# A change to a kernel

A Trainium2 kernel in raw Bass for eight cores. Each change is traced through the code before it is run; then its result is given, and at the end why.

## The inputs

From the reference program:

~~~python
D_MODEL = 1024
BATCH = 8
SEQ = 4096
DEPTH = 1
DA_HEADS = 4
DA_HEAD_DIM = 64
DA_V_DIM = 2 * DA_HEAD_DIM
DA_WIDTH = DA_HEADS * DA_V_DIM
QK_WIDTH = DA_HEADS * 2 * DA_HEAD_DIM
FT_GROUPS = 4
FT_GROUP_DIM = 128
FT_WIDTH = FT_GROUPS * FT_GROUP_DIM
MIX_WIDTH = DA_WIDTH + FT_WIDTH
IN_PROJ_WIDTH = 2 * QK_WIDTH + DA_WIDTH + FT_WIDTH
D_FF = 2816
CONV_WIDTH = 3
Q_BLOCK = 128
EPS = 1e-6
SUBLN_EPS = 1e-5
def setup_inputs(seed: int = 0) -> dict:
    key = jax.random.key(seed)
    ks = jax.random.split(key, 16)
    f32 = jnp.float32
    nrm = lambda k, shape, s: (jax.random.normal(k, shape, f32) * s)
    return {
        "x": jax.random.normal(ks[0], (BATCH, SEQ, D_MODEL), f32),
        "g_mix": 1.0 + nrm(ks[1], (DEPTH, D_MODEL), 0.02),
        "w_in": nrm(ks[2], (DEPTH, D_MODEL, IN_PROJ_WIDTH), D_MODEL ** -0.5),
        "lambda_q1": nrm(ks[3], (DEPTH, DA_HEAD_DIM), 0.1),
        "lambda_k1": nrm(ks[4], (DEPTH, DA_HEAD_DIM), 0.1),
        "lambda_q2": nrm(ks[5], (DEPTH, DA_HEAD_DIM), 0.1),
        "lambda_k2": nrm(ks[6], (DEPTH, DA_HEAD_DIM), 0.1),
        "g_subln": 1.0 + nrm(ks[7], (DEPTH, DA_V_DIM), 0.02),
        "w_ft": nrm(ks[8], (DEPTH, FT_GROUPS, FT_GROUP_DIM, FT_GROUP_DIM), FT_GROUP_DIM ** -0.5),
        "w_out": nrm(ks[9], (DEPTH, MIX_WIDTH, D_MODEL), MIX_WIDTH ** -0.5),
        "g_ffn": 1.0 + nrm(ks[10], (DEPTH, D_MODEL), 0.02),
        "w_up": nrm(ks[11], (DEPTH, D_MODEL, 2 * D_FF), D_MODEL ** -0.5),
        "w_conv": nrm(ks[12], (DEPTH, CONV_WIDTH, 2 * D_FF), CONV_WIDTH ** -0.5),
        "b_conv": nrm(ks[13], (DEPTH, 2 * D_FF), 0.01),
        "w_down": nrm(ks[14], (DEPTH, D_FF, D_MODEL), D_FF ** -0.5),
        "g_final": 1.0 + nrm(ks[15], (D_MODEL,), 0.02),
    }
~~~

## The kernel

This version passes the check below. Parts that the changes do not touch are left out, as marked.

~~~python
import math
from contextlib import ExitStack
import numpy as np
import concourse.bass as bass
import concourse.mybir as mybir
from concourse.bass_utils import run_bass_kernel_spmd
F32 = mybir.dt.float32
BF16 = mybir.dt.bfloat16
F16 = mybir.dt.float16
I32 = mybir.dt.int32
AF = mybir.ActivationFunctionType
ALU = mybir.AluOpType
AX = mybir.AxisListType
S_LEN = 4096
D = 1024
NT = S_LEN // 128
KC = D // 128
NH = 4
DFF = 2816
NCH = DFF // 128
EPS = 1e-6
SUBLN_EPS = 1e-5
LAMBDA_INIT = 0.8 - 0.6 * math.exp(0.0)
SLOPES = [2.0 ** (-8.0 * (h + 1) / NH) for h in range(NH)]
PI_IN = 3.1415925
FT_NORM = 1.0 / math.sqrt(4096.0 * 128.0)
def build_program():
# ... lines 28 to 30 left out
    x_d = dr("x", [S_LEN, D])
# ... lines 32 to 36 left out
    wout_d = dr("w_out", [D, D])
    gffn_d = dr("g_ffn", [D])
# ... lines 39 to 41 left out
    wdn_d = dr("w_down", [DFF, D])
    gfin_d = dr("g_final", [D])
    y_d = dr("y", [S_LEN, D], F32, "ExternalOutput")
    wup_s = nc.dram_tensor("wup_s", [NCH, 128, 2 * KC * 128], BF16).ap()
    y_s = nc.dram_tensor("y_s", [64, 128, 512], BF16).ap()
    with ExitStack() as st:
        def sb(name, shape, dt, stack=st):
            return stack.enter_context(nc.sbuf_tensor(name, shape, dt))
        def sem(name):
            return st.enter_context(nc.semaphore(name))
        mixT = sb("mixT", [128, 8, S_LEN], BF16)
        ident = sb("ident", [128, 128], BF16)
        gsub = sb("gsub", [128, 128], F32)
        wcv = sb("wcv", [128, 4, 2 * NCH], F32)
        lams = sb("lams", [128, 8], F32)
        nbias = sb("nbias", [128, 1], F32)
        pt = st.enter_context(nc.psum_tensor("pt", [128, 1024], BF16))
        pa = st.enter_context(nc.psum_tensor("pa", [128, 1024], F32))
        pb = st.enter_context(nc.psum_tensor("pb", [128, 1024], F32))
        pc = st.enter_context(nc.psum_tensor("pc", [128, 1536], F32))
# ... lines 62 to 65 left out
        with ExitStack() as phab:
            QT = sb("QT", [128, NH, S_LEN], BF16, phab)
            KT = sb("KT", [128, NH, S_LEN], BF16, phab)
            VA = sb("VA", [128, NT, NH, 129], BF16, phab)
            with ExitStack() as ph:
                NX = 3
# ... lines 72 to 79 left out
                s_x = [sem("a_x%d" % i) for i in range(NX)]
# ... lines 81 to 83 left out
                s_sq, s_var, s_ln, s_rstd, s_xn = sem("a_sq"), sem("a_var"), sem("a_ln"), sem("a_rstd"), sem("a_xn")
                s_tr, s_hT, s_proj, s_v = sem("a_tr"), sem("a_hT"), sem("a_proj"), sem("a_v")
# ... lines 86 to 94 left out
                def a_sync(e):
                    def load_x(t):
                        if t >= NX:
                            e.wait_ge(s_xn, t - NX + 1)
                        e.dma_start(out=xt[t % NX][:], in_=x_d[t * 128:(t + 1) * 128, :]).then_inc(s_x[t % NX], 16)
# ... lines 100 to 120 left out
                def a_tensor(e):
                    e.wait_ge(s_ident, 1)
                    for sp in range(NSP + 1):
                        for tt in range(4):
                            t = sp * 4 + tt
                            if sp < NSP:
# ... lines 127 to 129 left out
                                for kc in range(KC):
                                    ins = e.transpose(pt[:, kc * 128:(kc + 1) * 128], xn[t % 2][:, kc * 128:(kc + 1) * 128], ident[:])
                                ins.then_inc(s_tr, 1)
                            if sp > 0:
                                hs = (sp - 1) % 2
                                for oi in range(tt * 3, tt * 3 + 3):
# ... lines 136 to 144 left out
                                    for kc in range(KC):
                                        ins = e.matmul(pc[:, bank * 512:(bank + 1) * 512], lhsT=win_sb[:, kc, col0:col0 + 128], rhs=hT[hs][:, kc, :], start=(kc == 0), stop=(kc == KC - 1))
                                    ins.then_inc(s_proj, 1)
                            if sp < NSP:
# ... lines 149 to 154 left out
                                for kc in range(KC):
                                    ins = e.matmul(pv[:, 0:512], lhsT=hT[sp % 2][:, kc, tt * 128:(tt + 1) * 128], rhs=win_sb[:, kc, 1024:1536], start=(kc == 0), stop=(kc == KC - 1))
                                ins.then_inc(s_v, 1)
                def a_scalar(e):
# ... lines 159 to 169 left out
                    for sp in range(NSP + 1):
                        for tt in range(4):
# ... lines 172 to 179 left out
                            if sp > 0:
                                for oi in range(tt * 3, tt * 3 + 3):
                                    n = (sp - 1) * 12 + oi
                                    if on_scalar(oi):
                                        e.wait_ge(s_proj, n + 1)
                                        dst = (QT, KT)[oi // 4]
# ... lines 186 to 188 left out
                def a_vector(e):
# ... lines 190 to 202 left out
                    for sp in range(NSP + 1):
                        for tt in range(4):
# ... lines 205 to 207 left out
                            if sp > 0:
                                for oi in range(tt * 3, tt * 3 + 3):
                                    n = (sp - 1) * 12 + oi
                                    if not on_scalar(oi):
                                        e.wait_ge(s_proj, n + 1)
                                        src = pc[:, n % 3 * 512:(n % 3 + 1) * 512]
                                        cols = slice((sp - 1) * 512, sp * 512)
                                        dst = QT[:, oi % 4, cols] if oi < 4 else KT[:, oi % 4, cols] if oi < 8 else mixT[:, 4 + oi % 4, cols]
# ... lines 216 to 236 left out
            with ExitStack() as ph:
# ... lines 238 to 261 left out
                s_ot, s_ss, s_var, s_ln, s_rstd = sem("b_ot"), sem("b_ss"), sem("b_var"), sem("b_ln"), sem("b_rstd")
                s_on, s_tr, s_mix = sem("b_on"), sem("b_tr"), sem("b_mix")
# ... lines 264 to 290 left out
                def b_tensor(e):
                    def qk(si):
# ... lines 293 to 298 left out
                        for c in range(2):
                            ins = e.matmul(ps[:, c * 512:(c + 1) * 512], lhsT=KT[c * 64:(c + 1) * 64, h, kt * 128:(kt + 1) * 128], rhs=QT[c * 64:(c + 1) * 64, h, r * 512:(r + 1) * 512], start=True, stop=not inr)
                        if inr:
                            e.wait_ge(s_Bt, 4 * (h + 1))
                            for c in range(2):
                                ins = e.matmul(ps[:, c * 512:(c + 1) * 512], lhsT=ident16[:], rhs=Bt[:, a, :], start=False, stop=True)
                        ins.then_inc(s_qk, 1)
                    def av(si):
# ... lines 307 to 310 left out
                        for c in range(2):
                            for j in range(4):
# ... lines 313 to 315 left out
                                ins = e.matmul(acc_ap(idx), lhsT=Eb[:, si % 3, c, j * 128:(j + 1) * 128], rhs=VA[:, kt, h, :], start=(opens and idx % 3 == 0), stop=(closes(r, kt) and idx in (2, 5, 7)))
# ... lines 317 to 319 left out
                    def turn(m):
                        e.wait_ge(s_on, 4 * (m + 1))
                        if m >= 1:
                            e.wait_ge(s_mix, m)
                        for j in range(4):
                            ins = e.transpose(pt[:, j * 128:(j + 1) * 128], on_t[:, j, :], ident[:])
                        ins.then_inc(s_tr, 1)
# ... lines 327 to 335 left out
                def b_scalar(e):
                    e.wait_ge(s_tabD, 3)
                    for h in range(NH):
                        for q in range(2):
                            ins = e.activation(out=fpm[:, h, q, :], in_=R2f[:], func=AF.Exp, scale=SLOPES[h] * (1 if q == 0 else -1))
                    ins.then_inc(s_fpm, 1)
                    e.wait_ge(s_tabD, 3 + 3 * NH)
                    def rstd(m):
# ... lines 344 to 346 left out
                        e.activation(out=ssb[:], in_=ssb[:], func=AF.Exp, scale=-0.5).then_inc(s_rstd, 1)
                    for si, (n, h, r, kt) in enumerate(steps):
                        a = kt - 4 * r
                        ps = pa if si % 2 == 0 else pb
# ... lines 351 to 353 left out
                        e.activation(out=Eb[:, si % 3, :, :].rearrange("p c n -> p (c n)"), in_=ps[:, 0:1024], func=AF.Exp, bias=colb[:, h, a + 28:a + 29], scale=0.125).then_inc(s_exp, 1)
# ... lines 355 to 357 left out
                def b_vector(e):
# ... lines 359 to 361 left out
                    e.tensor_copy(out=ident16[:], in_=ident[:]).then_inc(s_tabD, 1)
                    for h in range(NH):
                        e.tensor_scalar(out=colb[:, h, 0:28], in0=Rcol[:, 0:28], scalar1=SLOPES[h], scalar2=None, op0=ALU.mult).then_inc(s_tabD, 1)
                        e.tensor_scalar(out=colb[:, h, 32:60], in0=Rcol[:, 32:60], scalar1=-SLOPES[h], scalar2=None, op0=ALU.mult).then_inc(s_tabD, 1)
                        e.memset(colb[:, h, 28:32], 0.0).then_inc(s_tabD, 1)
                    e.wait_ge(s_tabD, 1)
                    def bias_tables(h):
                        for a in range(4):
# ... lines 370 to 375 left out
                            e.scalar_tensor_tensor(out=Tf[:], in0=Tf[:], scalar=-1.0, in1=Tf[:], op0=ALU.mult, op1=ALU.max).then_inc(s_Tf, 1)
                            e.wait_ge(s_Tf, 4 * k + 2)
                            e.tensor_tensor(out=Tf[:], in0=Tf[:], in1=Qr[:], op=ALU.add).then_inc(s_Tf, 1)
                            e.wait_ge(s_Tf, 4 * k + 3)
                            e.tensor_scalar(out=Tf[:], in0=Tf[:], scalar1=-8.0 * SLOPES[h], scalar2=None, op0=ALU.mult).then_inc(s_Tf, 1)
# ... lines 381 to 385 left out
                    for _, r in blocks:
                        num_before.append(num_before[-1] + (16 if r > 0 else 8))
                    def combine(m):
                        h, r = blocks[m]
                        for idx in range(8):
                            e.tensor_scalar(out=num[:, idx, :], in0=oul(0, idx), scalar1=fpm[:, h, 0, idx % 4:idx % 4 + 1], scalar2=None, op0=ALU.mult).then_inc(s_num, 1)
                        if r > 0:
                            for idx in range(8):
                                e.wait_ge(s_num, num_before[m] + idx + 1)
                                e.scalar_tensor_tensor(out=num[:, idx, :], in0=oul(1, idx), scalar=fpm[:, h, 1, idx % 4:idx % 4 + 1], in1=num[:, idx, :], op0=ALU.mult, op1=ALU.add).then_inc(s_num, 1)
# ... lines 396 to 398 left out
                        for idx in range(8):
                            e.tensor_scalar(out=Pn[:, idx, :], in0=num[:, idx, 0:128], scalar1=rden[:, idx:idx + 1], scalar2=None, op0=ALU.mult).then_inc(s_nrm, 1)
                        e.wait_ge(s_nrm, 9 * (m + 1))
                        e.scalar_tensor_tensor(out=o_t[:], in0=Pn[:, 4:8, :], scalar=lams[:, 4:5], in1=Pn[:, 0:4, :], op0=ALU.mult, op1=ALU.add).then_inc(s_ot, 1)
                        e.wait_ge(s_ot, m + 1)
                        for j in range(4):
                            e.scalar_tensor_tensor(out=junkB[:, j, :], in0=o_t[:, j, :], scalar=1.0, in1=o_t[:, j, :], op0=ALU.mult, op1=ALU.mult, accum_out=ssb[:, j:j + 1]).then_inc(s_ss, 1)
                        e.wait_ge(s_ss, 4 * (m + 1))
                        e.tensor_scalar(out=ssb[:], in0=ssb[:], scalar1=1.0 / 128, scalar2=SUBLN_EPS, op0=ALU.mult, op1=ALU.add).then_inc(s_var, 1)
                    def normalize(m):
                        h, r = blocks[m]
                        e.wait_ge(s_rstd, m + 1)
                        if m >= 1:
                            e.wait_ge(s_tr, m)
                        for j in range(4):
                            e.scalar_tensor_tensor(out=on_t[:, j, :], in0=o_t[:, j, :], scalar=ssb[:, j:j + 1], in1=gsub[:], op0=ALU.mult, op1=ALU.mult).then_inc(s_on, 1)
                        e.wait_ge(s_tr, m + 1)
                        e.tensor_copy(out=mixT[:, h, r * 512:(r + 1) * 512], in_=pt[:, 0:512]).then_inc(s_mix, 1)
                    bias_tables(0)
                    e.wait_ge(s_fpm, 1)
                    for si, (n, h, r, kt) in enumerate(steps):
                        if si + 2 < len(steps) and h + 1 < NH and si + 2 == inr_steps_of[h][-1]:
                            bias_tables(h + 1)
                        if closes(r, kt):
                            g = group_of(n, r, kt)
                            t = 0 if kt == NT - 1 else 1
                            if g >= 1 and kt != NT - 1 and n >= 1:
                                e.wait_ge(s_num, num_before[n])
                            for bk in range(3):
# ... lines 428 to 432 left out
                                e.tensor_copy(out=Oul[:, t, bk, 0:w_], in_=pc[:, bk * 512:bk * 512 + w_]).then_inc(s_oev, 1)
                            if kt == NT - 1:
# ... lines 435 to 437 left out
                        elif n >= 1 and kt == 26:
                            normalize(n - 1)
                    combine(len(blocks) - 1)
                    normalize(len(blocks) - 1)
                with nc.Block(no_gpsimd_drain=True) as block:
                    block.sync(b_sync)
                    block.gpsimd(b_pool)
                    block.tensor(b_tensor)
# ... lines 446 to 451 stand in the diff
            wfs = sb("wfs", [128, 4, 128], F32, ph)
            WC = sb("WC", [128, 256], F32, ph)
            G = sb("G", [128, 4, 256], BF16, ph)
            ci = sb("ci", [128, 128], I32, ph)
            ci2 = sb("ci2", [128, 2, 128], I32, ph)
            part_i = sb("part_i", [128, 1], I32, ph)
# ... lines 458 to 473 left out
            Y2 = [sb("Y2_%d" % i, [128, YC, 512], BF16, ph) for i in range(4)]
            SC128 = 2.0 * PI_IN / 128.0
            SC64 = 2.0 * PI_IN / 64.0
            SC4096 = 2.0 * PI_IN / 4096.0
            s_iota, s_prep, s_sin, s_wfs = sem("d_iota"), sem("d_prep"), sem("d_sin"), sem("d_wfs")
            s_gm, s_G, s_T2, s_phs, s_ph, s_MB = sem("d_gm"), sem("d_G"), sem("d_T2"), sem("d_phs"), sem("d_ph"), sem("d_MB")
            s_z, s_zev, s_y, s_yev = sem("d_z"), sem("d_zev"), sem("d_y"), sem("d_yev")
# ... lines 481 to 487 stand in the diff
                for b in range(NB1):
                    e.wait_ge(s_yev, b + 1)
                    e.dma_start(out=y_s[b, :, :], in_=Yb[b % 4][:]).then_inc(s_yst[b % 4], 16)
                for i in range(4):
                    e.wait_ge(s_yst[i], 16 * NB1 // 4)
                src = y_s.rearrange("b (r k) c -> r b k c", r=2)
                for q in range(NQ):
                    if q >= 4:
# ... lines 496 to 510 stand in the diff
                for g in range(4):
                    for ri in range(2):
                        c0 = g * 256 + ri * 128
                        ins = e.matmul(pa[:, c0:c0 + 128], lhsT=WC[:, ri * 128:(ri + 1) * 128], rhs=wfs[:, g, :], start=True, stop=True)
                ins.then_inc(s_gm, 1)
                e.wait_ge(s_G, 1)
                def step_z(b):
                    ps = pa[:, (b % 2) * 512:(b % 2 + 1) * 512]
                    if b >= 2:
                        e.wait_ge(s_zev, b - 1)
                    for g in range(4):
                        for ri in range(2):
                            ins = e.matmul(ps[ri * 64:(ri + 1) * 64, g * 128:(g + 1) * 128], lhsT=mixT[:, 4 + g, b:S_LEN:64], rhs=G[:, g, ri * 128:(ri + 1) * 128], start=(g == 0), stop=(g == 3))
                    ins.then_inc(s_z, 1)
                def step_y(b):
                    ps = pb[:, (b % 2) * 512:(b % 2 + 1) * 512]
# ... lines 527 to 531 left out
                    e.matmul(ps, lhsT=MB[:, b, :], rhs=Zb[b % 4][:], start=True, stop=True).then_inc(s_y, 1)
# ... lines 533 to 538 left out
                for q in range(NQ):
                    e.wait_ge(s_y2[q % 4], 32 * (q // 4 + 1))
                    for g in range(4):
                        m = 4 * q + g
                        ps = pc[:, (m % 3) * 512:(m % 3 + 1) * 512]
                        if m >= 3:
                            e.wait_ge(s_fA if (m - 3) % 2 == 0 else s_fD, (m - 3) // 2 + 1)
                        for k in range(YC):
                            ins = e.matmul(ps[:, k * 64:(k + 1) * 64], lhsT=Y2[q % 4][:, k, g * 128:(g + 1) * 128], rhs=T2[:], start=(k == 0), stop=(k == YC - 1))
# ... lines 548 to 554 stand in the diff
                    e.activation(out=WC[:, half * 128:(half + 1) * 128], in_=ci2[:, half, :], func=AF.Sin, scale=SC128, bias=nbias[:, 0:1]).then_inc(s_sin, 1)
                for c in range(4):
                    e.wait_ge(s_ph, c + 1)
                    e.activation(out=MB[:, c * 16:(c + 1) * 16, :], in_=PH[c % 2][:], func=AF.Sin, scale=SC4096, bias=nbias[:, 0:1]).then_inc(s_MB, 1)
                    if c == 0:
                        e.wait_ge(s_T2, 1)
                        e.activation(out=T2[:], in_=t2_i[:], func=AF.Sin, scale=SC64, bias=nbias[:, 0:1]).then_inc(s_T2, 1)
                for b in range(NB1):
                    e.wait_ge(s_y, b + 1)
                    if b >= 4:
                        e.wait_ge(s_yst[b % 4], 16 * (b // 4))
# ... lines 566 to 572 stand in the diff
                e.wait_ge(s_prep, 1)
                e.tensor_scalar(out=ci[:], in0=ci[:], scalar1=pcol[:, 0:1], scalar2=None, op0=ALU.mult).then_inc(s_prep, 1)
                e.wait_ge(s_prep, 2)
                e.tensor_single_scalar(out=ci2[:, 0, :], in_=ci[:], scalar=96, op=ALU.add).then_inc(s_prep, 1)
                e.tensor_single_scalar(out=row_i[:], in_=row_i[:], scalar=4095, op=ALU.bitwise_and).then_inc(s_prep, 1)
# ... lines 578 to 585 left out
                e.tensor_scalar(out=offc[:, 0:1], in0=ricol[:], scalar1=-1024.0, scalar2=3072.0, op0=ALU.mult, op1=ALU.add).then_inc(s_phs, 1)
                e.tensor_scalar(out=offc[:, 1:2], in0=ricol[:], scalar1=3072.0, scalar2=None, op0=ALU.mult).then_inc(s_phs, 1)
                e.tensor_scalar(out=offc[:, 2:3], in0=ricol[:], scalar1=-16.0, scalar2=48.0, op0=ALU.mult, op1=ALU.add).then_inc(s_phs, 1)
                e.tensor_copy(out=p64[:], in_=p64_i[:]).then_inc(s_phs, 1)
                e.wait_ge(s_phs, 8)
                e.tensor_scalar(out=offt[:, 0:64], in0=kp[:, 0:64], scalar1=0.0, scalar2=offc[:, 0:1], op0=ALU.mult, op1=ALU.add).then_inc(s_phs, 1)
                e.tensor_scalar(out=offt[:, 64:128], in0=kp[:, 64:128], scalar1=0.0, scalar2=offc[:, 1:2], op0=ALU.mult, op1=ALU.add).then_inc(s_phs, 1)
                e.tensor_scalar(out=t2_i[:], in0=t2_i[:], scalar1=p64[:, 0:1], scalar2=offc[:, 2:3], op0=ALU.mult, op1=ALU.add).then_inc(s_phs, 1)
# ... lines 594 to 596 left out
                e.tensor_scalar(out=G[:].rearrange("p g n -> p (g n)"), in0=pa[:], scalar1=FT_NORM, scalar2=None, op0=ALU.mult).then_inc(s_G, 1)
                for c in range(4):
                    if c >= 2:
                        e.wait_ge(s_MB, c - 1)
                    for i in range(16):
                        b = c * 16 + i
                        e.scalar_tensor_tensor(out=PH[c % 2][:, i, :], in0=kp[:], scalar=row[:, b:b + 1], in1=offt[:], op0=ALU.mult, op1=ALU.add).then_inc(s_phs, 1)
                    e.wait_ge(s_phs, 11 + 16 * (c + 1))
                    e.tensor_single_scalar(out=PH[c % 2][:], in_=PH[c % 2][:], scalar=4095, op=ALU.bitwise_and).then_inc(s_ph, 1)
                for b in range(NB1):
                    e.wait_ge(s_z, b + 1)
                    if b >= 4:
                        e.wait_ge(s_y, b - 3)
# ... lines 610 to 616 stand in the diff
                block.tensor(d_tensor)
# ... lines 618 to 793 stand in the diff
                    if g >= 4:
                        e.wait_ge(s_yn, g - 3)
                    e.activation(out=junkF[:], in_=x1[:, g % NX1, :], func=AF.Square, accum_out=ssE[:, j:j + 1]).then_inc(s_sqE, 1)
                    e.wait_ge(s_varE, g + 1)
                    e.activation(out=ssE[:, j:j + 1], in_=ssE[:, j:j + 1], func=AF.Ln).then_inc(s_lnE, 1)
                    e.wait_ge(s_lnE, g + 1)
# ... lines 800 to 888 stand in the diff
                block.tensor(f_tensor)
                block.scalar(f_scalar)
                block.vector(f_vector)
    return nc
def kernel(**inputs):
# ... lines 894 to 907 left out
    res = run_bass_kernel_spmd(nc, in_maps, core_ids=list(range(B)))
    return np.stack([np.asarray(r["y"], dtype=np.float32) for r in res.results], axis=0)
~~~

## The check

Each version is built for the chip and then run in the instruction-level simulator with its race detector on. The run must end, and the outputs must be finite and agree with the reference within bounds. A version can fail by a data race, a semaphore race, a deadlock, NaN or inf, wrong values, a read of memory that it has not written, or a refusal by the build. The simulator fills memory that was never written with NaN and refuses most reads of bytes that still belong to an earlier tile.

## Change 1, to the kernel above

~~~diff
--- before.py
+++ after.py
@@ -446,6 +446,10 @@
                     block.scalar(b_scalar)
                     block.vector(b_vector)
         Wdn = sb("Wdn", [128, NCH, D], BF16)
+        Wout = sb("Wout", [128, KC, D], BF16)
+        gfin = sb("gfin", [128, D], F32)
+        gffn = sb("gffn", [128, D], F32)
+        s_wd, s_wo, s_gf = sem("f_wd"), sem("f_wo"), sem("f_gf")
         with ExitStack() as ph:
             NB1 = 64
             YC = 8
@@ -481,7 +485,6 @@
             s_yst = [sem("d_yst%d" % i) for i in range(4)]
             s_y2 = [sem("d_y2_%d" % i) for i in range(4)]
             s_f, s_fA, s_fD = sem("d_f"), sem("d_fA"), sem("d_fD")
-            s_wd = sem("d_wd")
             NQ = 64 // YC
             def d_sync(e):
                 e.dma_start(out=wfs[:], in_=wft_d.rearrange("g c d -> c g d")).then_inc(s_wfs, 16)
@@ -496,15 +499,16 @@
                         e.wait_ge(s_f, 4 * (q - 3))
                     for ro in range(2):
                         e.dma_start(out=Y2[q % 4][ro * 64:(ro + 1) * 64, :, :], in_=src[ro, :, q * YC:(q + 1) * YC, :]).then_inc(s_y2[q % 4], 16)
-                e.wait_ge(s_wd, 16 * NCH)
+                e.dma_start(out=gfin[:], in_=gfin_d.partition_broadcast(128)).then_inc(s_gf, 16)
+                e.dma_start(out=gffn[:], in_=gffn_d.partition_broadcast(128)).then_inc(s_gf, 16)
             def d_pool(e):
                 e.iota(ci[:], pattern=[[1, 128]], base=0, channel_multiplier=0)
                 e.iota(part_i[:], pattern=[[0, 1]], base=0, channel_multiplier=1)
                 e.iota(row_i[:], pattern=[[1, NB1]], base=0, channel_multiplier=64)
                 e.iota(kp_i[:], pattern=[[0, 2], [1, 64]], base=0, channel_multiplier=0)
                 e.iota(t2_i[:], pattern=[[1, 64]], base=0, channel_multiplier=0).then_inc(s_iota, 1)
-                for i in range(NCH):
-                    e.dma_start(out=Wdn[:, i, :], in_=wdn_d[i * 128:(i + 1) * 128, :]).then_inc(s_wd, 16)
+                for c in range(4):
+                    e.dma_start(out=Wout[:, 2 * c:2 * c + 2, :], in_=wout_d[c * 256:(c + 1) * 256, :].rearrange("(k p) n -> p k n", p=128)).then_inc(s_wo, 16)
             def d_tensor(e):
                 e.wait_ge(s_sin, 2)
                 e.wait_ge(s_wfs, 16)
@@ -548,7 +552,9 @@
                         ins.then_inc(s_f, 1)
             def out_cols(m):
                 q, g = divmod(m, 4)
-                return mixT[:, 4 + g, :].rearrange("p (kb kq) -> p kq kb", kq=64)[:, q * YC:(q + 1) * YC, :]
+                return mixT[:, 4 + g, :].rearrange("p (kb kq) -> p kb kq", kq=64)[:, :, q * YC:(q + 1) * YC]
+            def out_sums(m):
+                return pc[:, (m % 3) * 512:(m % 3 + 1) * 512].rearrange("p (k n) -> p n k", k=YC)
             def d_scalar(e):
                 for half in range(2):
                     e.wait_ge(s_prep, 5 + half)
@@ -566,7 +572,7 @@
                     e.activation(out=Yb[b % 4][:], in_=pb[:, (b % 2) * 512:(b % 2 + 1) * 512], func=AF.Copy).then_inc(s_yev, 1)
                 for m in range(0, 4 * NQ, 2):
                     e.wait_ge(s_f, m + 1)
-                    e.activation(out=out_cols(m), in_=pc[:, (m % 3) * 512:(m % 3 + 1) * 512].rearrange("p (k n) -> p k n", k=YC), func=AF.Copy).then_inc(s_fA, 1)
+                    e.activation(out=out_cols(m), in_=out_sums(m), func=AF.Copy).then_inc(s_fA, 1)
             def d_vector(e):
                 e.wait_ge(s_iota, 1)
                 e.tensor_copy(out=pcol[:], in_=part_i[:]).then_inc(s_prep, 1)
@@ -610,7 +616,7 @@
                     e.tensor_copy(out=Zb[b % 4][:], in_=pa[:, (b % 2) * 512:(b % 2 + 1) * 512]).then_inc(s_zev, 1)
                 for m in range(1, 4 * NQ, 2):
                     e.wait_ge(s_f, m + 1)
-                    e.tensor_copy(out=out_cols(m), in_=pc[:, (m % 3) * 512:(m % 3 + 1) * 512].rearrange("p (k n) -> p k n", k=YC)).then_inc(s_fD, 1)
+                    e.tensor_copy(out=out_cols(m), in_=out_sums(m)).then_inc(s_fD, 1)
             with nc.Block(no_gpsimd_drain=True) as block:
                 block.sync(d_sync)
                 block.gpsimd(d_pool)
@@ -618,176 +624,158 @@
                 block.scalar(d_scalar)
                 block.vector(d_vector)
         with ExitStack() as ph:
-            NX1 = 5
-            Wout = sb("Wout", [128, KC, D], BF16, ph)
-            gfin = sb("gfin", [128, D], F32, ph)
-            gffn = sb("gffn", [128, D], F32, ph)
+            NX1 = 7
+            NB = 8
+            HU = 2 * NCH
             x1 = sb("x1", [128, NX1, D], F32, ph)
             xn2 = [sb("xn2_%d" % i, [128, D], BF16, ph) for i in range(2)]
-            h2T = sb("h2T", [128, KC, 514], BF16, ph)
             aT = sb("aT", [128, NCH, 512], BF16, ph)
             wup = [sb("wup%d" % i, [128, 2, KC, 128], BF16, ph) for i in range(3)]
-            tgv = [sb("tgv%d" % i, [128, 2, 256], F32, ph) for i in range(3)]
+            tgv = [sb("tgv%d" % i, [128, 2, 2, 256], F32, ph) for i in range(3)]
             junkF = sb("junkF", [128, D], BF16, ph)
             ssE = sb("ssE", [128, 4], F32, ph)
             ssF = sb("ssF", [128, 8], F32, ph)
-            hr = sb("hr", [128, KC, 8], BF16, ph)
-            s_gf = sem("f_gf")
-            s_wo = [sem("f_wo0"), sem("f_wo1")]
-            s_woD, s_woA = sem("f_woD"), sem("f_woA")
             s_x = [sem("f_xin%d" % i) for i in range(NX1)]
             s_y = [sem("f_y%d" % i) for i in range(NX1)]
             s_wup = [sem("f_wup%d" % i) for i in range(3)]
             s_outp, s_x1, s_sq, s_var, s_ln, s_rstd, s_xn = (sem("f_" + n) for n in ("outp", "x1", "sq", "var", "ln", "rstd", "xn"))
-            s_tr, s_h2T, s_halo = sem("f_tr"), sem("f_h2T"), sem("f_halo")
+            s_tr, s_h2T, s_edge = sem("f_tr"), sem("f_h2T"), sem("f_edge")
             s_up, s_ctr, s_cnv, s_silu, s_aT = sem("f_up"), sem("f_ctr"), sem("f_cnv"), sem("f_silu"), sem("f_aT")
             s_down, s_res, s_sqE, s_varE, s_lnE, s_rstdE, s_yn = (sem("f_" + n) for n in ("down", "res", "sqE", "varE", "lnE", "rstdE", "yn"))
-            fronts = [("tile", g) for g in range(4)] + [("halo", 0)] + [("tile", g) for g in range(4, NT)]
-            f_of = {g: k for k, (what, g) in enumerate(fronts) if what == "tile"}
-            F_HALO = 4
-            NB = 8
-            units = [(b, i, half) for b in range(NB) for i in range(NCH) for half in range(2)]
-            def front_tokens(k):
-                what, g = fronts[k]
-                if what == "halo":
-                    return slice(512, 512 + 7 * 512, 512), 7, x1[0:7, 4, :], 4
-                return slice(g * 128, (g + 1) * 128), 128, x1[:, g % NX1, :], g % NX1
-            def x1_uses(k):
-                slot = front_tokens(k)[3]
-                return sum(front_tokens(q)[3] == slot for q in range(k + 1))
+            HEAD = 5
+            up_buf = (pc, pa, pb)
+            def fronts_of(b):
+                return list(range(4 * b + HEAD, min(4 * b + HEAD + 4, NT)))
+            def banks(q):
+                return up_buf[q % 3][:, 0:1024].rearrange("p (h n) -> p h n", h=2)
             def f_sync(e):
                 def load_wup(n):
                     if n >= 3:
-                        e.wait_ge(s_up, 4 * (n - 2))
+                        e.wait_ge(s_up, 2 * (n - 2))
                     e.dma_start(out=wup[n % 3][:].rearrange("p a k c -> p (a k c)"), in_=wup_s[n % NCH, :, :]).then_inc(s_wup[n % 3], 16)
-                def load_x(k):
-                    tok, _, dst, slot = front_tokens(k)
-                    if k < 2:
-                        e.wait_ge(s_woD if k == 0 else s_woA, 4)
-                    elif k == f_of[4]:
-                        e.wait_ge(s_xn, F_HALO + 1)
-                    elif k > f_of[4]:
-                        g = fronts[k][1]
-                        e.wait_ge(s_y[slot], 16 * (g // NX1))
-                    e.dma_start(out=dst, in_=x_d[tok, :]).then_inc(s_x[slot], 16)
+                def load_x(T):
+                    if T >= NX1:
+                        e.wait_ge(s_y[T % NX1], 16 * (T // NX1))
+                    e.dma_start(out=x1[:, T % NX1, :], in_=x_d[T * 128:(T + 1) * 128, :]).then_inc(s_x[T % NX1], 16)
                 def store_y(g):
                     e.wait_ge(s_yn, g + 1)
                     e.dma_start(out=y_d[g * 128:(g + 1) * 128, :], in_=x1[:, g % NX1, :]).then_inc(s_y[g % NX1], 16)
-                e.dma_start(out=gfin[:], in_=gfin_d.partition_broadcast(128)).then_inc(s_gf, 16)
-                e.dma_start(out=gffn[:], in_=gffn_d.partition_broadcast(128)).then_inc(s_gf, 16)
-                for kc in range(0, KC, 2):
-                    if kc >= 2:
-                        e.wait_ge(s_woD, kc // 2)
-                    e.dma_start(out=x1[:, 0, :], in_=wout_d[kc * 128:(kc + 1) * 128, :]).then_inc(s_wo[0], 16)
-                for k in range(5):
-                    load_x(k)
+                for T in range(HEAD):
+                    load_x(T)
                 e.wait_ge(s_wupc, 16 * 2 * KC)
                 load_wup(0)
                 load_wup(1)
                 for b in range(NB):
+                    fr = fronts_of(b)
+                    for T in fr[0:2]:
+                        load_x(T)
                     for i in range(NCH):
                         n = b * NCH + i
                         if n + 2 < NB * NCH:
                             load_wup(n + 2)
                     for j in range(4):
-                        if b < NB - 1:
-                            load_x(f_of[4 * b + 4 + j])
                         store_y(4 * b + j)
+                        if j + 2 < len(fr):
+                            load_x(fr[j + 2])
                 for slot in range(NX1):
                     e.wait_ge(s_y[slot], 16 * len(range(slot, NT, NX1)))
             def f_pool(e):
-                for kc in range(1, KC, 2):
-                    if kc >= 3:
-                        e.wait_ge(s_woA, kc // 2)
-                    e.dma_start(out=x1[:, 1, :], in_=wout_d[kc * 128:(kc + 1) * 128, :]).then_inc(s_wo[1], 16)
-                for u, (b, i, half) in enumerate(units):
+                for i in range(NCH):
+                    e.dma_start(out=Wdn[:, i, :], in_=wdn_d[i * 128:(i + 1) * 128, :]).then_inc(s_wd, 16)
+                for u in range(NB * NCH):
+                    b, i = divmod(u, NCH)
                     if i == 0 and b >= 1:
-                        e.wait_ge(s_down, 8 * (b - 1) + 4 * (half + 1))
+                        e.wait_ge(s_down, 8 * b)
                     e.wait_ge(s_silu, u + 1)
                     e.wait_ge(s_cnv, 4 * (u + 1))
-                    e.tensor_tensor(out=aT[:, i, half * 256:half * 256 + 256], in0=tgv[u % 3][:, 0, :], in1=tgv[u % 3][:, 1, :], op=ALU.mult).then_inc(s_aT, 1)
+                    e.tensor_tensor(out=aT[:, i, :], in0=tgv[u % 3][:, 0, :, :].rearrange("p h n -> p (h n)"), in1=tgv[u % 3][:, 1, :, :].rearrange("p h n -> p (h n)"), op=ALU.mult).then_inc(s_aT, 1)
             def f_tensor(e):
-                def out_proj(k):
-                    tok, n, _, _ = front_tokens(k)
-                    pp = pa if k % 2 == 0 else pb
-                    if k >= 2:
-                        e.wait_ge(s_x1, k - 1)
-                    if k >= 5:
-                        b = fronts[k][1] // 4 - 1
-                        e.wait_ge(s_cnv, 4 * 2 * NCH * (b + 1))
+                def out_proj(T):
+                    pp = pa if T % 2 == 0 else pb
+                    if T >= 2:
+                        e.wait_ge(s_x1, T - 1)
                     for half in range(2):
                         for kc in range(KC):
-                            ins = e.matmul(pp[0:n, half * 512:(half + 1) * 512], lhsT=mixT[:, kc, tok], rhs=Wout[:, kc, half * 512:(half + 1) * 512], start=(kc == 0), stop=(kc == KC - 1))
+                            ins = e.matmul(pp[:, half * 512:(half + 1) * 512], lhsT=mixT[:, kc, T * 128:(T + 1) * 128], rhs=Wout[:, kc, half * 512:(half + 1) * 512], start=(kc == 0), stop=(kc == KC - 1))
                     ins.then_inc(s_outp, 1)
-                def turn(k):
-                    n = front_tokens(k)[1]
-                    e.wait_ge(s_xn, k + 1)
-                    if k >= 1:
-                        e.wait_ge(s_h2T, k)
+                def turn(T):
+                    e.wait_ge(s_xn, T + 1)
+                    if T >= 1:
+                        e.wait_ge(s_h2T, T)
                     for kc in range(KC):
-                        ins = e.transpose(pt[:, kc * 128:kc * 128 + n], xn2[k % 2][0:n, kc * 128:(kc + 1) * 128], ident[0:n, 0:n])
+                        ins = e.transpose(pt[:, kc * 128:(kc + 1) * 128], xn2[T % 2][:, kc * 128:(kc + 1) * 128], ident[:])
                     ins.then_inc(s_tr, 1)
-                e.wait_ge(s_woD, 4)
-                e.wait_ge(s_woA, 4)
-                for k in range(5):
-                    out_proj(k)
-                    turn(k)
+                def up(b, i, gv):
+                    q = 2 * i + gv
+                    n = b * HU + q
+                    if q >= 3:
+                        e.wait_ge(s_cnv, 2 * (n - 2))
+                    pp = banks(q)
+                    ck = b * NCH + i
+                    for half in range(2):
+                        if i == 0 and gv == 0:
+                            e.wait_ge(s_h2T, 4 * b + 3 if half == 0 else min(4 * b + 5, NT))
+                        lo, hi = b * 512 + half * 256 - 1, b * 512 + half * 256 + 257
+                        o = 0
+                        if lo < 0:
+                            lo, o = 0, 1
+                        hi = min(hi, S_LEN)
+                        for kc in range(KC):
+                            ins = e.matmul(pp[:, half, o:o + hi - lo], lhsT=wup[ck % 3][:, gv, kc, :], rhs=mixT[:, kc, lo:hi], start=(kc == 0), stop=(kc == KC - 1))
+                    ins.then_inc(s_up, 1)
+                def down(g):
+                    b, j = divmod(g, 4)
+                    if g >= 1:
+                        e.wait_ge(s_res, g)
+                    for half in range(2):
+                        for i in range(NCH):
+                            if j == 0 and half == 0:
+                                e.wait_ge(s_aT, b * NCH + i + 1)
+                            ins = e.matmul(pc[:, half * 512:(half + 1) * 512], lhsT=aT[:, i, j * 128:(j + 1) * 128], rhs=Wdn[:, i, half * 512:(half + 1) * 512], start=(i == 0), stop=(i == NCH - 1))
+                        ins.then_inc(s_down, 1)
+                e.wait_ge(s_wo, 64)
+                for T in range(HEAD):
+                    out_proj(T)
+                    if T >= 1:
+                        turn(T - 1)
+                turn(HEAD - 1)
                 for b in range(NB):
+                    e.wait_ge(s_x1, min(4 * b + HEAD, NT))
+                    if b >= 1:
+                        e.wait_ge(s_res, 4 * b)
+                    e.wait_ge(s_edge, 3 if b < NB - 1 else 6)
                     for i in range(NCH):
-                        n = b * NCH + i
-                        for half in range(2):
-                            u = 2 * n + half
-                            pp = pa if u % 2 == 0 else pb
-                            if i == 0 and half == 0:
-                                e.wait_ge(s_h2T, 4 * b + 5)
-                                e.wait_ge(s_halo, 2 * b + 2)
-                                e.wait_ge(s_x1, 4 * b + 5)
-                            if half == 0:
-                                e.wait_ge(s_wup[n % 3], 16 * (n // 3 + 1))
-                            for gv in range(2):
-                                if u >= 2:
-                                    e.wait_ge(s_cnv, 4 * (u - 2) + 2 * gv + 2)
-                                for kc in range(KC):
-                                    ins = e.matmul(pp[:, gv * 512:gv * 512 + 258], lhsT=wup[n % 3][:, gv, kc, :], rhs=h2T[:, kc, half * 256:half * 256 + 258], start=(kc == 0), stop=(kc == KC - 1))
-                                ins.then_inc(s_up, 1)
+                        e.wait_ge(s_wup[(b * NCH + i) % 3], 16 * ((b * NCH + i) // 3 + 1))
+                        for gv in range(2):
+                            up(b, i, gv)
+                    fr = fronts_of(b)
+                    if fr:
+                        e.wait_ge(s_cnv, 2 * (HU * (b + 1) - 2))
+                        out_proj(fr[0])
+                    e.wait_ge(s_wd, 16 * NCH)
+                    e.wait_ge(s_cnv, 2 * (HU * (b + 1) - 1))
                     for j in range(4):
-                        g = 4 * b + j
-                        e.wait_ge(s_aT, 2 * NCH * b + 2 * NCH - (1 if j < 2 else 0))
-                        for half in range(2):
-                            if g >= 1 and half == 0:
-                                e.wait_ge(s_res, g)
-                            for i in range(NCH):
-                                ins = e.matmul(pc[:, half * 512:(half + 1) * 512], lhsT=aT[:, i, j * 128:(j + 1) * 128], rhs=Wdn[:, i, half * 512:(half + 1) * 512], start=(i == 0), stop=(i == NCH - 1))
-                            ins.then_inc(s_down, 1)
-                        if b < NB - 1:
-                            k = f_of[g + 4]
-                            out_proj(k)
-                            if j >= 1:
-                                turn(k - 1)
-                    if b < NB - 1:
-                        turn(f_of[4 * b + 7])
+                        down(4 * b + j)
+                        if j == 0:
+                            e.wait_ge(s_cnv, 2 * HU * (b + 1))
+                        if j + 1 < len(fr):
+                            out_proj(fr[j + 1])
+                        if j < len(fr):
+                            turn(fr[j])
             def f_scalar(e):
-                def square(k):
-                    n, src = front_tokens(k)[1:3]
-                    e.wait_ge(s_x1, k + 1)
-                    if k >= 2:
-                        e.wait_ge(s_tr, k - 1)
-                    c = k % 8
-                    e.activation(out=xn2[k % 2][0:n, :], in_=src, func=AF.Square, accum_out=ssF[0:n, c:c + 1]).then_inc(s_sq, 1)
-                    e.wait_ge(s_var, k + 1)
-                    e.activation(out=ssF[0:n, c:c + 1], in_=ssF[0:n, c:c + 1], func=AF.Ln).then_inc(s_ln, 1)
-                    e.wait_ge(s_ln, k + 1)
-                    e.activation(out=ssF[0:n, c:c + 1], in_=ssF[0:n, c:c + 1], func=AF.Exp, scale=-0.5).then_inc(s_rstd, 1)
-                def transposed(k):
-                    n = front_tokens(k)[1]
-                    e.wait_ge(s_tr, k + 1)
-                    what, g = fronts[k]
-                    dst = hr[:, :, 0:7] if what == "halo" else h2T[:, :, 1 + g % 4 * 128:1 + g % 4 * 128 + 128]
-                    if k >= 5:
-                        b = g // 4
-                        e.wait_ge(s_up, 4 * NCH * b)
-                        e.wait_ge(s_halo, 2 * b + 2)
-                    e.activation(out=dst, in_=pt[:].rearrange("p (k m) -> p k m", k=KC)[:, :, 0:n], func=AF.Copy).then_inc(s_h2T, 1)
+                def square(T):
+                    e.wait_ge(s_x1, T + 1)
+                    if T >= 2:
+                        e.wait_ge(s_tr, T - 1)
+                    c = T % 8
+                    e.activation(out=xn2[T % 2][:], in_=x1[:, T % NX1, :], func=AF.Square, accum_out=ssF[:, c:c + 1]).then_inc(s_sq, 1)
+                    e.wait_ge(s_var, T + 1)
+                    e.activation(out=ssF[:, c:c + 1], in_=ssF[:, c:c + 1], func=AF.Ln).then_inc(s_ln, 1)
+                    e.wait_ge(s_ln, T + 1)
+                    e.activation(out=ssF[:, c:c + 1], in_=ssF[:, c:c + 1], func=AF.Exp, scale=-0.5).then_inc(s_rstd, 1)
+                def transposed(T):
+                    e.wait_ge(s_tr, T + 1)
+                    e.activation(out=mixT[:, :, T * 128:(T + 1) * 128], in_=pt[:].rearrange("p (k m) -> p k m", k=KC), func=AF.Copy).then_inc(s_h2T, 1)
                 def final_rstd(g):
                     j = g % 4
                     e.wait_ge(s_res, g + 1)
@@ -800,89 +788,92 @@
                     e.activation(out=ssE[:, j:j + 1], in_=ssE[:, j:j + 1], func=AF.Exp, scale=-0.5).then_inc(s_rstdE, 1)
                 def silu(u):
                     e.wait_ge(s_cnv, 4 * u + 2)
-                    e.activation(out=tgv[u % 3][:, 0, :], in_=tgv[u % 3][:, 0, :], func=AF.Silu).then_inc(s_silu, 1)
-                for kc in range(1, KC, 2):
-                    e.wait_ge(s_wo[1], 16 * (kc // 2 + 1))
-                    e.activation(out=Wout[:, kc, :], in_=x1[:, 1, :], func=AF.Copy).then_inc(s_woA, 1)
-                for k in range(5):
-                    square(k)
-                    transposed(k)
+                    e.activation(out=tgv[u % 3][:, 0, :, :], in_=tgv[u % 3][:, 0, :, :], func=AF.Silu).then_inc(s_silu, 1)
+                for T in range(HEAD):
+                    square(T)
+                    if T >= 1:
+                        transposed(T - 1)
+                transposed(HEAD - 1)
                 e.wait_ge(s_wcv, 32)
                 for b in range(NB):
                     for i in range(NCH):
-                        for half in range(2):
-                            u = 2 * (b * NCH + i) + half
-                            pp = pa if u % 2 == 0 else pb
-                            if u >= 3:
-                                e.wait_ge(s_aT, u - 2)
-                            for gv in range(2):
-                                ch = i + gv * NCH
-                                e.wait_ge(s_up, 2 * u + gv + 1)
-                                e.activation(out=tgv[u % 3][:, gv, :], in_=pp[:, gv * 512 + 1:gv * 512 + 257], func=AF.Identity, scale=wcv[:, 1, ch:ch + 1], bias=wcv[:, 3, ch:ch + 1]).then_inc(s_ctr, 1)
-                            if i > 0 or half > 0:
-                                silu(u - 1)
-                    silu(2 * NCH * (b + 1) - 1)
+                        u = b * NCH + i
+                        if u >= 3:
+                            e.wait_ge(s_aT, u - 2)
+                        for gv in range(2):
+                            ch = i + gv * NCH
+                            e.wait_ge(s_up, 2 * u + gv + 1)
+                            e.activation(out=tgv[u % 3][:, gv, :, :], in_=banks(2 * i + gv)[:, :, 1:257], func=AF.Identity, scale=wcv[:, 1, ch:ch + 1], bias=wcv[:, 3, ch:ch + 1]).then_inc(s_ctr, 1)
+                        if i > 0:
+                            silu(u - 1)
+                    silu(NCH * (b + 1) - 1)
+                    fr = fronts_of(b)
+                    if fr:
+                        square(fr[0])
                     for j in range(4):
-                        g = 4 * b + j
-                        if b < NB - 1:
-                            k = f_of[g + 4]
-                            square(k)
-                            if j >= 1:
-                                transposed(k - 1)
-                        final_rstd(g)
-                    if b < NB - 1:
-                        transposed(f_of[4 * b + 7])
+                        final_rstd(4 * b + j)
+                        if j < len(fr):
+                            transposed(fr[j])
+                        if j + 1 < len(fr):
+                            square(fr[j + 1])
             def f_vector(e):
-                def residual(k):
-                    n, dst, slot = front_tokens(k)[1:4]
-                    pp = pa if k % 2 == 0 else pb
-                    e.wait_ge(s_x[slot], 16 * x1_uses(k))
-                    e.wait_ge(s_outp, k + 1)
-                    e.tensor_tensor(out=dst, in0=dst, in1=pp[0:n, :], op=ALU.add).then_inc(s_x1, 1)
-                    c = k % 8
-                    e.wait_ge(s_sq, k + 1)
-                    e.tensor_scalar(out=ssF[0:n, c:c + 1], in0=ssF[0:n, c:c + 1], scalar1=1.0 / D, scalar2=EPS, op0=ALU.mult, op1=ALU.add).then_inc(s_var, 1)
-                    e.wait_ge(s_rstd, k + 1)
-                    e.scalar_tensor_tensor(out=xn2[k % 2][0:n, :], in0=dst, scalar=ssF[0:n, c:c + 1], in1=gffn[0:n, :], op0=ALU.mult, op1=ALU.mult).then_inc(s_xn, 1)
-                for kc in range(0, KC, 2):
-                    e.wait_ge(s_wo[0], 16 * (kc // 2 + 1))
-                    e.tensor_copy(out=Wout[:, kc, :], in_=x1[:, 0, :]).then_inc(s_woD, 1)
-                e.memset(h2T[:, :, 0:1], 0.0).then_inc(s_halo, 1)
+                def residual(T):
+                    pp = pa if T % 2 == 0 else pb
+                    xs = x1[:, T % NX1, :]
+                    e.wait_ge(s_x[T % NX1], 16 * (T // NX1 + 1))
+                    e.wait_ge(s_outp, T + 1)
+                    e.tensor_tensor(out=xs, in0=xs, in1=pp[:], op=ALU.add).then_inc(s_x1, 1)
+                def normed(T):
+                    xs = x1[:, T % NX1, :]
+                    c = T % 8
+                    e.wait_ge(s_sq, T + 1)
+                    e.tensor_scalar(out=ssF[:, c:c + 1], in0=ssF[:, c:c + 1], scalar1=1.0 / D, scalar2=EPS, op0=ALU.mult, op1=ALU.add).then_inc(s_var, 1)
+                    e.wait_ge(s_rstd, T + 1)
+                    e.scalar_tensor_tensor(out=xn2[T % 2][:], in0=xs, scalar=ssF[:, c:c + 1], in1=gffn[:], op0=ALU.mult, op1=ALU.mult).then_inc(s_xn, 1)
                 e.wait_ge(s_gf, 32)
                 e.wait_ge(s_wcv, 32)
-                for k in range(5):
-                    residual(k)
-                e.wait_ge(s_h2T, 5)
-                e.tensor_copy(out=h2T[:, :, 513:514], in_=hr[:, :, 0:1]).then_inc(s_halo, 1)
+                for T in range(HEAD):
+                    residual(T)
+                    if T == HEAD - 1:
+                        e.wait_ge(s_x1, HEAD)
+                        for buf in up_buf:
+                            e.memset(buf[:, 0:1], 0.0).then_inc(s_edge, 1)
+                    normed(T)
                 for b in range(NB):
+                    e.wait_ge(s_edge, 3 if b < NB - 1 else 6)
                     for i in range(NCH):
-                        for half in range(2):
-                            u = 2 * (b * NCH + i) + half
-                            pp = pa if u % 2 == 0 else pb
-                            for gv in range(2):
-                                ch = i + gv * NCH
-                                e.wait_ge(s_ctr, 2 * u + gv + 1)
-                                e.scalar_tensor_tensor(out=tgv[u % 3][:, gv, :], in0=pp[:, gv * 512:gv * 512 + 256], scalar=wcv[:, 0, ch:ch + 1], in1=tgv[u % 3][:, gv, :], op0=ALU.mult, op1=ALU.add).then_inc(s_cnv, 1)
-                                e.wait_ge(s_cnv, 4 * u + 2 * gv + 1)
-                                e.scalar_tensor_tensor(out=tgv[u % 3][:, gv, :], in0=pp[:, gv * 512 + 2:gv * 512 + 258], scalar=wcv[:, 2, ch:ch + 1], in1=tgv[u % 3][:, gv, :], op0=ALU.mult, op1=ALU.add).then_inc(s_cnv, 1)
-                    if b < NB - 1:
-                        e.wait_ge(s_up, 4 * NCH * (b + 1))
-                        e.tensor_copy(out=h2T[:, :, 0:1], in_=h2T[:, :, 512:513]).then_inc(s_halo, 1)
-                        if b < NB - 2:
-                            e.tensor_copy(out=h2T[:, :, 513:514], in_=hr[:, :, b + 1:b + 2]).then_inc(s_halo, 1)
-                        else:
-                            e.memset(h2T[:, :, 513:514], 0.0).then_inc(s_halo, 1)
+                        u = b * NCH + i
+                        for gv in range(2):
+                            n = 2 * u + gv
+                            ch = i + gv * NCH
+                            dst = tgv[u % 3][:, gv, :, :]
+                            src = banks(2 * i + gv)
+                            e.wait_ge(s_ctr, n + 1)
+                            e.scalar_tensor_tensor(out=dst, in0=src[:, :, 0:256], scalar=wcv[:, 0, ch:ch + 1], in1=dst, op0=ALU.mult, op1=ALU.add).then_inc(s_cnv, 1)
+                            e.wait_ge(s_cnv, 2 * n + 1)
+                            e.scalar_tensor_tensor(out=dst, in0=src[:, :, 2:258], scalar=wcv[:, 2, ch:ch + 1], in1=dst, op0=ALU.mult, op1=ALU.add).then_inc(s_cnv, 1)
+                    fr = fronts_of(b)
+                    if fr:
+                        residual(fr[0])
+                        normed(fr[0])
                     for j in range(4):
                         g = 4 * b + j
                         xs = x1[:, g % NX1, :]
                         e.wait_ge(s_down, 2 * (g + 1))
                         e.tensor_tensor(out=xs, in0=xs, in1=pc[:, 0:1024], op=ALU.add).then_inc(s_res, 1)
-                        if b < NB - 1:
-                            residual(f_of[g + 4])
+                        if g == 4 * (NB - 1) - 1:
+                            e.wait_ge(s_res, g + 1)
+                            e.wait_ge(s_x1, NT)
+                            for buf in up_buf:
+                                e.memset(buf[:, 512 + 257:512 + 258], 0.0).then_inc(s_edge, 1)
                         e.wait_ge(s_sqE, g + 1)
                         e.tensor_scalar(out=ssE[:, j:j + 1], in0=ssE[:, j:j + 1], scalar1=1.0 / D, scalar2=EPS, op0=ALU.mult, op1=ALU.add).then_inc(s_varE, 1)
+                        if j + 1 < len(fr):
+                            residual(fr[j + 1])
                         e.wait_ge(s_rstdE, g + 1)
                         e.scalar_tensor_tensor(out=xs, in0=xs, scalar=ssE[:, j:j + 1], in1=gfin[:], op0=ALU.mult, op1=ALU.mult).then_inc(s_yn, 1)
+                        if j + 1 < len(fr):
+                            normed(fr[j + 1])
             with nc.Block(no_gpsimd_drain=True) as block:
                 block.sync(f_sync)
                 block.gpsimd(f_pool)
~~~

### Trace

1. The diff in order.
   - `Wout`, `gfin`, `gffn` join `Wdn` on the outer stack, with `s_wd`, `s_wo`, `s_gf`.
   - `d_sync` drops its `s_wd` wait and loads gfin and gffn.
   - `d_pool` casts `wout_d` into `Wout` by four DMAs instead of loading `Wdn`.
   - `out_cols`/`out_sums` swap loop order over `mixT` and `pc`.
   - The last phase: `x1` grows from 5 to 7 slots, `tgv` doubles, `h2T` and `hr` go. Normalised tiles return into `mixT`. Up products rotate over `pc`, `pa`, `pb`. Edge columns are zeroed through `s_edge`.

2. `out_cols`: the old output was `[kq, kb]` from `(k n)`. The new one is `mixT` as `[kb, kq slice]`, 64 by 8, from `p n k`, 64 by 8. kb pairs with n and kq with k both times, so the same values land in the same places.

3. Loads. `Wout` gets 4 DMAs of 16, and `e.wait_ge(s_wo, 64)` is the full sum. `s_gf` reaches 32 and the vector engine waits for 32. `Wdn` gets 22 DMAs, and `e.wait_ge(s_wd, 16 * NCH)` stands before the first `down`. The casts issue from GpSimd, where the Trainium skill (DMA: Bandwidth & Descriptors) places casting DMAs. `Wout`, `gfin` and `gffn` are on the outer stack, so they survive the phase change.

4. Is `mixT` overwritten while still needed? `transposed(T)` waits `s_tr` T+1; `turn(T)` waits `s_xn` T+1, which follows `s_x1` and `s_outp` of T. So `out_proj(T)` has finished with those columns. For the up product at b=0, half 0 reads columns 0 to 256, tiles 0 to 2, after `s_h2T` 3; half 1 reads to 512, tile 4, after 5. At b=3 the reads are 1535 to 1792 after 15, and to 2048 after 17. At b=7 the wait is `min(33, 32)`. Each covers its last tile.

5. PSUM rotation. There are 44 products per block, so q=41 uses pb, 42 pc, 43 pa. Product n waits `s_cnv` 2(n-2), which means n-3 is consumed. `out_proj(fr[0])`, tile 4b+5, is odd and uses pb after n=41 is consumed; `down(4b)` uses pc after n=42; tile 4b+6 uses pa after n=43. The next block waits `s_res` 4b for pc and `s_x1` for pa and pb. The Trainium skill (PSUM — Partial Sum Buffer) forbids two engines on one bank at once, and these waits separate them.

6. Edge columns. At b=0, `lo, o = 0, 1` leaves column 0 to the three memsets, which follow `s_x1` 5 and precede `s_edge` 3. At b=7, half 1 writes 257 columns, bank columns 0 to 256, and column 257 comes from the memset at g=27, after `s_res` 28 and `s_x1` 32. No later projection overwrites it. A start flag clears bits and not data, so the zeros remain.

7. Slots and possible cycles. Tile 7 reuses slot 0 after `store_y(0)`; tile 9 at b=1 reuses slot 2, stored in block 0. At b=6 `fronts_of` gives 29, 30, 31; at b=7 nothing. `residual(fr[1])` needs `out_proj(fr[1])`, which needs `s_x1` 4b+5 and the convolutions and stands behind `down(4b)`. `square(fr[1])` follows `transposed(fr[0])`, whose turn needs `s_xn` of fr[0], already given. `residual(fr[2])` at j=1 needs the store of 4b, whose `s_yn` came at j=0. No cycle appears.

8. `tgv` and `aT`: scalar waits `s_aT` u-2 before reusing a slot; pool waits both `s_silu` u+1 and `s_cnv` 4(u+1), and at i=0 `s_down` 8b. Both convolution steps are separated by `s_cnv` 2n+1. These are ordered.

9. Does the last phase fit? Per partition, in bytes, the outer tensors are mixT 65536, Wdn 45056, Wout 16384, gfin and gffn 8192: 135168. Small outer ones are ident 256, gsub 512, wcv 704, lams 32, nbias 4: 1508. Inside the phase: x1 28672, xn2 4096, aT 22528, wup 12288, tgv 12288, junkF 2048, ssE and ssF 48: 81968. The sum is 218644. The Trainium skill (SBUF — State Buffer) gives 224 KiB active, less 16 KiB descriptor scratch, so about 208 KiB or 212992 bytes. The excess is 5652 bytes.

10. Does the same sum hold for the passing code? There x1 is 20480, h2T 8224, hr 128, tgv 6144, the rest equal. The total is 218644 - 8192 + 8352 - 6144 = 212660, 332 bytes below 212992. So the passing version agrees with that limit, and the change adds 5984 net. GpSimd DMAs are still used, so their scratch is still needed. The constructor line is left out, so a smaller scratch cannot be excluded.

11. The Fourier phase now carries `Wout`, `gfin` and `gffn` as well, 24576 bytes more. Y2 alone is 32768; widths seen in use put MB at 16384, two PH at 16384 if four bytes wide, Zb and Yb at 8192 if four two-byte buffers each, and the small tables near 9000. With 136676 outer bytes this is about 219400, also above 212992. Its declarations are partly left out, so step 9 is the firmer sum.

12. Weighing. The synchronisation, indices and edge values close on printed lines; the riskiest new access, `mixT` rewritten in place, closes on the `s_xn` and `s_tr` chain. Space does not close: two phases exceed the documented usable bytes, while the former version fits by a few hundred. An allocation refusal would come at build time, before any run. The forecast is that the build refuses the kernel for lack of SBUF, with a pass remaining possible if the unseen constructor frees the scratch.

Verdict before the run: the build refuses it (chance of passing: 33 in 100).

### Result

The version passed the check. It also gave the right result on a Trainium2 chip.

## Why change 1 passed

A near version failed with a data race:

~~~text
PsumBankConflict: PSUM bank conflict (core 0): PE WRITE(pc) and the earlier DVE WRITE(pc) both use PSUM bank 5, partitions 0-31, and nothing orders them: the earlier instruction is DVE instruction #1746 and engine PE is only synchronized with DVE instructions through #1745.
Prior Instruction I-34245 : DVE Memset out=[dt.float32@pc_set:[[1536, 128], [1, 1]]] mode=Const constant=0  update:S[f_edge]++1
Current Instruction I-23929 :  PE Matmult out=[dt.float32@pc_set+1:[[1536, 128], [1, 257]]] in=[dt.bfloat16@mixT_set:[[32768, 128], [1, 257]], dt.bfloat16@wup0_set:[[2048, 128], [1, 128]]] start_tensor_calc=True stop_tensor_calc=False tile_size=(128, 128) tile_position=(0, 0) 
~~~

From that version to this one:

~~~diff
--- before.py
+++ after.py
@@ -744,4 +744,5 @@
                     if b >= 1:
                         e.wait_ge(s_res, 4 * b)
+                    e.wait_ge(s_edge, 3 if b < NB - 1 else 6)
                     for i in range(NCH):
                         e.wait_ge(s_wup[(b * NCH + i) % 3], 16 * ((b * NCH + i) // 3 + 1))
@@ -834,13 +835,11 @@
                 for T in range(HEAD):
                     residual(T)
+                    if T == HEAD - 1:
+                        e.wait_ge(s_x1, HEAD)
+                        for buf in up_buf:
+                            e.memset(buf[:, 0:1], 0.0).then_inc(s_edge, 1)
                     normed(T)
-                for buf in up_buf:
-                    e.memset(buf[:, 0:1], 0.0).then_inc(s_edge, 1)
-                e.wait_ge(s_edge, 3)
                 for b in range(NB):
-                    if b == NB - 1:
-                        for buf in up_buf:
-                            e.memset(buf[:, 512 + 257:512 + 258], 0.0).then_inc(s_edge, 1)
-                        e.wait_ge(s_edge, 6)
+                    e.wait_ge(s_edge, 3 if b < NB - 1 else 6)
                     for i in range(NCH):
                         u = b * NCH + i
@@ -863,4 +862,9 @@
                         e.wait_ge(s_down, 2 * (g + 1))
                         e.tensor_tensor(out=xs, in0=xs, in1=pc[:, 0:1024], op=ALU.add).then_inc(s_res, 1)
+                        if g == 4 * (NB - 1) - 1:
+                            e.wait_ge(s_res, g + 1)
+                            e.wait_ge(s_x1, NT)
+                            for buf in up_buf:
+                                e.memset(buf[:, 512 + 257:512 + 258], 0.0).then_inc(s_edge, 1)
                         e.wait_ge(s_sqE, g + 1)
                         e.tensor_scalar(out=ssE[:, j:j + 1], in0=ssE[:, j:j + 1], scalar1=1.0 / D, scalar2=EPS, op0=ALU.mult, op1=ALU.add).then_inc(s_varE, 1)
~~~

The place most easily broken is PSUM shared by DVE and PE: DVE zeroes an edge column with `e.memset(buf[:, 0:1], 0.0)`, and PE writes the other columns of the same bank.

In the near version the memsets followed the last `normed(T)`, and only DVE itself waited for `s_edge`. PE knew DVE only through #1745, likely the `s_xn` increment of the last `normed`. Memset #1746 into `pc` then stood unordered against the first `Matmult`, whose 257 columns at offset 1 match b = 0, half 0. The columns are disjoint, but the bank is shared. The skill page on PSUM forbids two engines on one bank and quadrant at once, whatever the address, and the message applies that rule.

This version closes it on PE: `e.wait_ge(s_edge, 3 if b < NB - 1 else 6)`, before any up product. The memsets also moved ahead of the last `normed`, so the `s_xn` count that `turn(HEAD - 1)` waits for now comes after them as well. The earlier projections are also done, since `residual` waits for `s_outp` and the memsets wait for `s_x1` at `HEAD`.

The near version's second memsets, at `b == NB - 1`, had the same gap (not run). Now they follow `s_res` 28 and `s_x1` 32, and PE waits for 6. No cycle results: `residual(31)` comes at j = 1 of block 6, before the g = 27 wait. The chip result was also right.

The trace in hindsight. Step 9 went wrong in its limit: "about 208 KiB or 212992 bytes". Its sum, 218644, recounts correctly, yet the build accepted it, so this program's limit is at least that. The skill page's usable figure, which takes off a 16 KiB scratch, was not the limit the build applied here, while 224 KiB active is 229376 bytes and holds the sum. Step 10 took 332 bytes of slack in the earlier version as support. Fitting under a bound does not show that the bound is the builder's, and step 10 itself left the scratch size open; step 12 repeated that doubt but still weighed the refusal as the likelier outcome. Step 11 made a second verdict of partly assumed sizes, which fell with it.

Step 6 gave the memsets' order as "precede `s_edge` 3" without naming who waits. The printed PE line `e.wait_ge(s_edge, 3 if b < NB - 1 else 6)` is the wait that closes it for both sets of memsets, and step 5 discussed engine conflicts without the memsets. Step 12 accordingly named the `mixT` rewrite, not this, as the riskiest access.

To carry over. When one engine zeroes a column of a PSUM bank that TensorE then fills beside it, check that TensorE itself waits for the zeroing, even though the columns are disjoint. A space total above a page's usable figure but below the active size does not settle a refusal while the scratch reservation is unseen.
